# A change to a kernel

A Trainium2 kernel in Tile. Each change is traced through the code before it is run; then its result is given, and at the end why.

## The inputs

From the reference program:

~~~python
D_MODEL = 1024
BATCH = 1
SEQ = 256
DEPTH = 2
CHUNK = 64
N_MEM = 256
ROPE_THETA = 10000.0
LN_EPS = 1e-5
POOL_GROUPS = 4
POOL_GROUP_DIM = 128
POOL_WINDOWS = (2, 4, 8, 16)
POOL_WIDTH = POOL_GROUPS * POOL_GROUP_DIM
ATT_HEADS = 8
ATT_HEAD_DIM = 64
ATT_WIDTH = ATT_HEADS * ATT_HEAD_DIM
IDX_HEADS = 8
IDX_HEAD_DIM = 64
TOPK_MAX = 256
Q_BLOCK = 128
MEM_HEADS = 4
MEM_HEAD_DIM = 128
MEM_WIDTH = MEM_HEADS * MEM_HEAD_DIM
N_BRANCH = 3
BRANCH_WIDTH = 512
IN_WIDTHS = (POOL_WIDTH, ATT_WIDTH, ATT_WIDTH, ATT_WIDTH, IDX_HEADS * IDX_HEAD_DIM,
             IDX_HEAD_DIM, IDX_HEADS, MEM_WIDTH, N_BRANCH * D_MODEL)
D_IN = sum(IN_WIDTHS)
N_EXPERTS = 16
N_GROUPS = 4
EXPERTS_PER_GROUP = N_EXPERTS // N_GROUPS
TOP_K_EXPERTS = 2
GROUP_SCORE_TOPK = 2
D_EXPERT = 512
MOE_BLOCK = 128
DN_ALPHA = (2 * DEPTH) ** 0.25
DN_BETA = (8 * DEPTH) ** -0.25
kernel_name = 'hybrid_pool_dsa_mem_moe_deepnorm'
_drawn_inputs = setup_inputs
def setup_inputs(seed: int = 0) -> dict:
    key = jax.random.key(seed)
    ks = jax.random.split(key, 20)
    f32 = jnp.float32
    nrm = lambda k, shape, scale: jax.random.normal(k, shape, f32) * scale
    return {
        'x': nrm(ks[0], (BATCH, SEQ, D_MODEL), 1.0),
        'mem': nrm(ks[1], (BATCH, N_MEM, D_MODEL), 1.0),
        'positions': jnp.broadcast_to(jnp.arange(SEQ, dtype=jnp.int32)[None], (BATCH, SEQ)),
        'w_in': nrm(ks[2], (DEPTH, D_MODEL, D_IN), D_MODEL ** -0.5),
        'b_in': nrm(ks[3], (DEPTH, D_IN), 0.02),
        'pool_w': nrm(ks[4], (DEPTH, POOL_GROUPS, POOL_GROUP_DIM, POOL_GROUP_DIM), POOL_GROUP_DIM ** -0.5),
        'pool_scale': 1.0 + nrm(ks[5], (DEPTH, POOL_WIDTH), 0.02),
        'w_mem_kv': nrm(ks[6], (DEPTH, D_MODEL, 2 * MEM_WIDTH), D_MODEL ** -0.5),
        'w_br': nrm(ks[7], (DEPTH, N_BRANCH, BRANCH_WIDTH, D_MODEL), DN_BETA * BRANCH_WIDTH ** -0.5),
        'w_out': nrm(ks[8], (DEPTH, D_MODEL, D_MODEL), DN_BETA * D_MODEL ** -0.5),
        'ln1_g': 1.0 + nrm(ks[9], (DEPTH, D_MODEL), 0.02),
        'ln1_b': nrm(ks[10], (DEPTH, D_MODEL), 0.02),
        'w_router': nrm(ks[11], (D_MODEL, N_EXPERTS), D_MODEL ** -0.5),
        'router_bias': nrm(ks[12], (N_EXPERTS,), 0.01),
        'w1': nrm(ks[13], (DEPTH, N_EXPERTS, D_MODEL, D_EXPERT), D_MODEL ** -0.5),
        'w3': nrm(ks[14], (DEPTH, N_EXPERTS, D_MODEL, D_EXPERT), D_MODEL ** -0.5),
        'w2': nrm(ks[15], (DEPTH, N_EXPERTS, D_EXPERT, D_MODEL), DN_BETA * D_EXPERT ** -0.5),
        'ln2_g': 1.0 + nrm(ks[16], (DEPTH, D_MODEL), 0.02),
        'ln2_b': nrm(ks[17], (DEPTH, D_MODEL), 0.02),
    }
def setup_inputs(seed=0):
    import zlib
    import numpy as np
    out = dict(_drawn_inputs(seed))
    spreads = {}
    factors = {'b_in': 3.962, 'pool_scale': 6.046}
    for name, (base, spread) in spreads.items():
        noise = np.random.default_rng([zlib.crc32(name.encode()), seed]).standard_normal(out[name].shape)
        drawn = base * np.exp(spread * noise) if base else spread * noise
        out[name] = __import__('jax').numpy.asarray(drawn.astype(out[name].dtype))
    for name, factor in factors.items():
        out[name] = (out[name] * factor).astype(out[name].dtype)
    return out
~~~

## The kernel

This version passes the check below. Parts that the changes do not touch are left out, as marked.

~~~python
import math
from contextlib import ExitStack
import numpy as np
import concourse.bacc as _bacc
import concourse.bass as bass
import concourse.tile as tile
from concourse import mybir
from concourse.bass_utils import run_bass_kernel_spmd
F32 = mybir.dt.float32
F32R = mybir.dt.float32r
BF = mybir.dt.bfloat16
I32 = mybir.dt.int32
U32 = mybir.dt.uint32
AF = mybir.ActivationFunctionType
OP = mybir.AluOpType
AX = mybir.AxisListType
PSUM = bass.MemoryType.PSUM
D = 1024
T = 256
NL = 2
NE = 16
CAP = 64
ALPHA = float((2 * NL) ** 0.25)
EPS = 1e-5
WINDOWS = (2, 4, 8, 16)
LOOK = 2
BACK = 2.0
POLL = 2
GLIM = 2.6
VLIM = 1.0
TOL = 0.0
HOOK = None
C_ID, C_RK, C_I4, C_SGN, C_INVF, C_N = 0, 128, 192, 196, 197, 198
P_BC, P_PS, P_LN, P_RB, P_N = 0, 90, 98, 162, 178
L_WR, L_FIX, L_ONE, L_TRI, L_N = 0, 128, 192, 320, 448
B_IQ, B_Q, B_K, B_MQ, B_U, B_G, B_IKW, NB = 0, 4, 8, 12, 16, 20, 44, 45
class Clock:
    WAIT = 0.15
    SAME = {"P": 0.0, "V": 0.12, "A": 0.12, "G": 0.12}
    def __init__(self):
        self.c = {e: 0.0 for e in "PVAG"}
        self.w, self.r, self.banks, self.psum = {}, {}, {}, set()
    @staticmethod
    def _key(a):
        ap = a.ap
        lo = a.offset % ap[0][0]
        return a.tensor.name, lo, lo + sum((c - 1) * st for st, c in ap[1:]) + 1
    @staticmethod
    def _size(a):
        n = 1
        for _, c in a.ap[1:]:
            n *= c
        return n
    def when(self, a, e):
        n, lo, hi = self._key(a)
        return max([t + (self.WAIT if by != e else self.SAME[e]) for l, h, t, by in self.w.get(n, ()) if l < hi and lo < h], default=0.0)
    def now(self, e):
        return max(self.c[e], self.c["P"])
    def alloc(self, tag, bufs, t):
        b = self.banks.setdefault(tag, [None] * bufs)
        old = b[-bufs]
        n = t.tensor.name
        b.append(n)
        self.psum.add(n)
        self.w[n] = [(0, 1 << 20, self.r.get(old, 0.0), "")]
        return t
    def bank(self, tag, k):
        b = self.banks.get(tag)
        if b is None:
            return 0.0
        bufs = {"pj": 2, "at": 4, "tr": 2}[tag]
        return max(self.r.get(b[len(b) - bufs + i], 0.0) for i in range(k))
# ... lines 73 to 89 left out
    def add(self, e, outs, ins, kind):
        t = self.c[e]
        for a in ins + outs:
            t = max(t, self.when(a, e))
        t += self.cost(e, outs, ins, kind)
        self.c[e] = t
        for a in ins:
            n = a.tensor.name
            self.r[n] = max(self.r.get(n, 0.0), t)
        for a in outs:
            n, lo, hi = self._key(a)
            self.w[n] = [x for x in self.w.get(n, ()) if not (lo <= x[0] and x[1] <= hi)] + [(lo, hi, t, e)]
class Engine:
    def __init__(self, eng, key, clock):
        self.eng, self.key, self.clock = eng, key, clock
    def __getattr__(self, kind):
        f = getattr(self.eng, kind)
        def call(*args, **kw):
            aps = [a for a in args if hasattr(a, "tensor")]
            outs = [kw[k] for k in ("out", "accum_out") if k in kw]
            if "out" not in kw:
                outs.insert(0, aps.pop(0))
            ins = aps + [v for k, v in kw.items() if k not in ("out", "accum_out") and hasattr(v, "tensor")]
            self.clock.add(self.key, outs, ins, kind)
            r = f(*args, **kw)
            if HOOK is not None:
                HOOK(r, self.key, self.clock.c[self.key], outs[0].tensor.name)
            return r
        return call
def body(tc, out, xT, xtok, memT, pos, cst, par, lay, pw, vb, lnr, wi, wik, wm, wb, wo, w1, w3, w2):
# ... lines 120 to 122 left out
    V, S, G, PE = (Engine(e, k, clk) for e, k in ((nc.vector, "V"), (nc.scalar, "A"), (nc.gpsimd, "G"), (nc.tensor, "P")))
    ctx.enter_context(tc.manual_schedule())
    cp = ctx.enter_context(tc.tile_pool(name="cp", bufs=1))
    slots = ctx.enter_context(tc.tile_pool(name="slots", bufs=1))
    sm = ctx.enter_context(tc.tile_pool(name="sm", bufs=2))
    ps = ctx.enter_context(tc.tile_pool(name="ps", bufs=2, space=PSUM))
    def pj(name):
        return clk.alloc("pj", 2, ps.tile([128, 512], F32, name=name, tag="pj", bufs=2))
    def at(name):
        return clk.alloc("at", 4, ps.tile([128, 512], F32, name=name, tag="at", bufs=4))
    def tr(name):
        return clk.alloc("tr", 2, ps.tile([128, 512], F32, name=name, tag="tr", bufs=2))
    NH = 24
    fl_ = [f"H{i}" for i in range(NH)]
    held = {}
    stream = []
    live = {}
    nxt = [0]
    limit = [0]
    def take(name, shape, dt=F32):
        assert fl_, (name, sorted(held))
        h = fl_.pop(0)
        held[name] = h
        return slots.tile(shape, dt, name=name, tag=h)
    def again(slot, name, shape, dt=F32):
        return slots.tile(shape, dt, name=name, tag=held[slot])
    def pump():
        while nxt[0] < len(stream) and fl_ and len(live) < limit[0]:
            key, shape, src = stream[nxt[0]]
            t = take("ck_" + "_".join(map(str, key)), shape)
            if key == (NL - 1, "w2", NE // 2 - 1, 3):
                for n in range(2):
                    nc.sync.dma_start(t[:, 4 * n:4 * n + 4], src[:, 4 * n:4 * n + 4])
            else:
                nc.sync.dma_start(t, src)
            live[key] = t
            nxt[0] += 1
    def free(*names):
        for n in names:
            fl_.append(held.pop(n))
        pump()
    def ring(n):
        limit[0] = n
        pump()
    def get(*key):
        return live[key]
    def done(*key):
        live.pop(key)
        free("ck_" + "_".join(map(str, key)))
    def done_as(name, *key):
        live.pop(key)
        held[name] = held.pop("ck_" + "_".join(map(str, key)))
    def plan(l):
        def add(key, src, c):
            stream.append(((l,) + key, [128, src.shape[-1] // c, c], src.rearrange("p (k c) -> p k c", c=c)))
# ... lines 178 to 180 left out
        for nm in order:
# ... lines 182 to 204 left out
    C = cp.tile([128, C_N], F32, name="C")
    P = cp.tile([128, P_N], F32, name="P")
    xt = cp.tile([128, 2, D], F32, name="xt")
    ident = C[:, C_ID:C_ID + 128]
    tri = cp.tile([128, 128], BF, name="tri")
    ones = cp.tile([128, 128], BF, name="ones")
    half = cp.tile([128, 2], F32, name="half")
    gs8 = cp.tile([128, 2, 8], F32, name="gs8")
    Z = {}
    def bc1(a, n):
        return a.rearrange("p (o k) -> p o k", o=1).broadcast_to([128, n, a.shape[-1]])
    def bcl(a, n):
        return a.rearrange("p (k o) -> p k o", o=1).broadcast_to([128, a.shape[-1], n])
    def bias(l, b):
        return P[:, P_BC + l * NB + b:P_BC + l * NB + b + 1]
    def ln_col(l, w, k):
        o = P_LN + (l * 4 + w) * 8 + k
        return P[:, o:o + 1]
# ... lines 223 to 241 left out
    def chain(g):
        chains.append([g, None])
    def flag(*names):
        return False, lambda: all(n in flags for n in names)
    def rdy(*aps, bank=None, n=1, e="P"):
        return True, lambda: (all(clk.when(a, e) <= clk.now(e) + (e != "P") * TOL for a in aps)
                              and (bank is None or clk.bank(bank, n) + clk.WAIT <= clk.now(e)))
    deferred = []
    def run_deferred():
        while deferred:
            deferred.pop(0)()
    def unit(view, a, b, fn):
        queue.append((first.pop() if first else split(view, a, b), fn))
        run_deferred()
        if len(queue) > LOOK:
            step()
    def step():
        (h, lo), fn = queue.pop(0)
        fn(h, lo)
        run_chains()
    def flush():
        while queue:
            run_deferred()
            step()
        run_deferred()
    def settle(upto=None):
        while chains and upto not in flags:
            n = len(chains), clk.c["P"]
            run_chains()
            if (len(chains), clk.c["P"]) == n:
                k = [c[1] for c in chains]
                run_chains(True)
                if k == [c[1] for c in chains]:
                    assert queue
                    flush()
    def split_x(raw, nm):
        hi = take(nm + "_h", [128, 8, 256], F32R)
        lo = take(nm + "_l", [128, 8, 256], F32R)
        for q in range(4):
            qs = slice(2 * q, 2 * q + 2)
            S.copy(hi[:, qs], raw[:, qs])
            V.tensor_tensor(lo[:, qs], raw[:, qs], hi[:, qs].bitcast(F32), op=OP.subtract)
        return hi, lo
    nsplit = [0]
    nmm = [0]
    def split(view, a, b):
        t = again(f"sp{nsplit[0] % 3}", "wsp", [128, 2, 1024], F32R)
        hi = t[:, 0, 0:a * b].rearrange("p (a b) -> p a b", b=b)
        lo = t[:, 1, 0:a * b].rearrange("p (a b) -> p a b", b=b)
        S.copy(hi, view)
        nsplit[0] += 1
        fast = clk.c["G"] + 2.3 < clk.c["P"] + GLIM and clk.c["V"] > clk.c["P"] + VLIM
        (G if fast else V).tensor_tensor(lo, view, hi.bitcast(F32), op=OP.subtract)
        return hi, lo
    def mm3(p, ah, al, bh, bl, first, last):
        PE.matmul(p, ah, bh, start=first, stop=False)
        PE.matmul(p, ah, bl, start=False, stop=False)
        PE.matmul(p, al, bh, start=False, stop=last)
        nmm[0] += 1
        if not last and nmm[0] % POLL == 0:
            run_chains()
    def unit_cm(l, nm, i, c, x, evac, m=128, last=False):
        ck = get(l, nm, i)
        def fn(h, lo):
            p = pj(nm)[0:m, 0:256]
            for k in range(8):
                mm3(p, h[:, k], lo[:, k], x[0][:, k], x[1][:, k], k == 0, k == 7)
            evac(p)
        unit(ck[:, :, c * m:(c + 1) * m], 8, m, fn)
        if last:
            done(l, nm, i)
    def units_cm4(l, nm, x, evac, which=(0, 1)):
        for i in which:
            for c in range(2):
                def ev(p, b=2 * i + c):
                    evac(b, p)
                    if b == 3:
                        flags[nm] = 1
                unit_cm(l, nm, i, c, x, ev, last=c == 1)
    def units_tm(l, nm, x, evac):
        for hf in range(2):
# ... lines 323 to 340 left out
    def swaps(s, t):
        for a, b in ((0, 32), (32, 0), (64, 96), (96, 64)):
            if a < 64:
                S.copy(s[a:a + 32], t[b:b + 32])
            else:
                V.tensor_copy(s[a:a + 32], t[b:b + 32])
                yield
    def rotate(t, s, nb):
        G.tensor_tensor(s, s, bc1(Z["sin"], nb), op=OP.mult)
        V.tensor_tensor(t, t, bc1(Z["cos"], nb), op=OP.mult)
        yield rdy(s, e="V")
        V.tensor_tensor(t, t, s, op=OP.add)
    def rstd_of(mv, meanwhile=None):
        ve = sm.tile([128, 2], F32, name="ve", tag="ve")
        y = sm.tile([128, 2], F32, name="yn", tag="yn")
        z = sm.tile([128, 2], F32, name="zn", tag="zn")
# ... lines 357 to 361 left out
        V.tensor_tensor(z, y, y, op=OP.mult)
        V.tensor_tensor(z, z, ve, op=OP.mult)
        V.scalar_tensor_tensor(y, z, 1.5, y, op0=OP.add, op1=OP.mult)
        return y
    def load_gb(l, w):
        gb = take("gb", [128, 2, D])
        o = (l * 4 + w) * D
        nc.gpsimd.dma_start(gb, bass.AP(tensor=lnr.tensor, offset=lnr.offset + o, ap=[[0, 128], [D, 2], [1, D]]))
        return gb
    def row_pairs(nm, lhs, rhs, i):
        K = 128 * (i + 1)
        done_ = {}
        def box(h):
            if h % 4 == 0:
                for d in range(2):
                    done_[h + d] = at(nm).rearrange("p (a k) -> p a k", k=256)
                for hh in range(h, h + 4):
                    r = slice((hh % 2) * 64, (hh % 2) * 64 + 64)
                    PE.matmul(done_[h + hh % 2][:, (hh - h) // 2, 0:K], lhs[r, hh // 2, i * 128:(i + 1) * 128], rhs(r, hh),
                              start=True, stop=True)
            return done_[h]
        return box
    def spread(l, w, hf):
        p = tr("ln")
        for kk in range(4):
            PE.transpose(p[:, kk * 128:(kk + 1) * 128], ln_col(l, w, 4 * hf + kk).broadcast_to([128, 128]), ident)
        return p
    def warm(n):
        p = at("warm")
        for i in range(n):
            PE.matmul(p.rearrange("p (a b) -> p a b", b=128)[:, 0:2], ones, bc1(ones, 2), start=True, stop=True)
# ... lines 393 to 432 left out
    def begin_layer(l):
        if l:
            for i in range(3):
                held[f"sp{i}"] = fl_.pop(0)
        return {"mkv": take("mkv", [128, 2, 4, 256])}
    def begin_aux():
        for a in ("aux", "aux2", "aux3"):
            Z[a] = take(a, [128, 2048])
# ... lines 441 to 444 left out
    for hf in range(2):
# ... lines 446 to 448 left out
    live[key] = ck
# ... lines 450 to 459 left out
    rc = cp.tile([128, 2], F32, name="rc")
# ... lines 461 to 472 left out
    for hf in range(2):
# ... lines 474 to 480 left out
    X = {"x": x0}
# ... lines 482 to 497 left out
    def mk_units(l, mem, mkv, which=(0, 1)):
        units_cm4(l, "mk", mem, lambda c, p: S.copy(mkv[:, 0, c], p), which)
    for l in range(NL):
        E = ahead
        def mem_units():
            mem = E["mem"]
            mkv = E["mkv"]
            if l == 0:
                mk_units(l, mem, mkv)
            mvv = mkv[:, 1].rearrange("p (i a) t -> p i (a t)", i=2)
            units_tm(l, "mv", mem, lambda i, hf, p: S.copy(mvv[:, i, hf * 256:(hf + 1) * 256], p))
# ... lines 509 to 525 left out
        iw = sm.tile([128, 2, 8], F32, name="iw", tag="iw", bufs=1)
        bmask = [aux[:, 512 + 256 * i:768 + 256 * i] for i in range(2)]
        def c_index():
# ... lines 529 to 547 left out
            for i in range(2):
                K = 128 * (i + 1)
# ... lines 550 to 569 left out
                for r in range(8):
                    m8 = sm.tile([128, 8], F32, name="m8", tag="m8")
# ... lines 572 to 590 left out
        def c_att():
# ... lines 592 to 594 left out
            for i in range(2):
                K = 128 * (i + 1)
                nk = i + 1
                mx = sm.tile([128, 8], F32, name="mx", tag="mx")
                nm = sm.tile([128, 8], F32, name="nm", tag="nm")
                su = sm.tile([128, 8], F32, name="su", tag="su")
# ... lines 601 to 650 left out
        def c_mem():
# ... lines 652 to 660 left out
            for i in range(2):
                ts_ = slice(i * 128, (i + 1) * 128)
                mx = sm.tile([128, 4], F32, name="mmx", tag="mmx")
                nm = sm.tile([128, 4], F32, name="mnm", tag="mnm")
                su = sm.tile([128, 4], F32, name="msu", tag="msu")
# ... lines 666 to 739 left out
        wc = sm.tile([128, 32], F32, name="wc", tag="wc", bufs=1)
# ... lines 741 to 757 left out
        def ev_bias(t, b0):
            return lambda c, p: S.activation(t[:, c], p, AF.Identity, bias=bias(l, b0 + c))
        units_cm4(l, "iq", x, ev_bias(iq, B_IQ))
        def ev(p):
            S.activation(ikw, p, AF.Identity, bias=bias(l, B_IKW)[0:72])
            flags["ikw"] = 1
# ... lines 764 to 784 left out
        def gate(n, c):
            b = 3 * c + n
            return gt[b // 8][:, b % 8]
# ... lines 788 to 808 left out
                    def ev(p, n=n, c=2 * cp_ + c):
                        raw = "att" not in flags or "memo" not in flags
                        S.activation(gate(n, c), p, AF.Identity if raw else AF.Sigmoid, bias=bias(l, B_G + 8 * n + c))
                        if raw:
                            raws.append(3 * c + n)
# ... lines 814 to 816 left out
        def begin_wb():
            free("x_h", "x_l", "aux", "aux3")
            mg.append(take("mg_0", [128, 2, 4, 256], F32R))
            ring(13)
# ... lines 821 to 824 left out
            def wb_mm(h, lo, n, k0):
                p = (pj("wb") if n < 2 else tr("wb"))[:, 0:256]
                for k in range(4):
                    mm3(p, h[:, k0 + k], lo[:, k0 + k], brs[n][:, 0, k], brs[n][:, 1, k], k == 0, k == 3)
                return p
# ... lines 830 to 853 left out
                def fin():
                    h, lo = mg[c // 4][:, 0, c % 4], mg[c // 4][:, 1, c % 4]
                    S.copy(h, m)
                    V.tensor_tensor(lo, m, h.bitcast(F32), op=OP.subtract)
# ... lines 858 to 861 left out
        st = sm.tile([128, 2, 4, 6], F32, name="st", tag="st")
# ... lines 863 to 915 left out
        mv = sm.tile([128, 2, 2], F32, name="mvar", tag="mvar")
        for i in range(2):
            V.bn_aggr(mv[:, i], st[:, i])
        nm = sm.tile([128, 2], F32, name="nmean", tag="mnm")
        nb = sm.tile([128, 2], F32, name="nb", tag="msu")
        lt = sm.tile([128, 2, 16], F32, name="lt", tag="r_lt", bufs=1)
        def centred():
            V.tensor_scalar(nm, mv[:, :, 0], -1.0, None, op0=OP.mult)
            for i in range(2):
                V.scalar_tensor_tensor(lt[:, i], wc[:, 0:16], nm[:, i:i + 1], lg[i], op0=OP.mult, op1=OP.add)
# ... lines 926 to 928 left out
        def rt(shape, name, dt=F32):
            return sm.tile(shape, dt, name=name, tag="r_" + name, bufs=1)
# ... lines 931 to 933 left out
        V.tensor_tensor(nb, nm, y, op=OP.mult)
# ... lines 935 to 973 left out
        V.tensor_scalar(mb, val, float(np.float32(2.0e38)), None, op0=OP.is_equal)
# ... lines 975 to 977 left out
        PE.matmul(rk[:, 16:32], tri, mb[:, 1], start=False, stop=True)
        PE.matmul(rk[:, 32:48], ones, mb[:, 0], start=True, stop=False)
        PE.matmul(rk[:, 32:48], ones, mb[:, 1], start=False, stop=True)
        rkv = rk[:, 0:48].rearrange("p (i e) -> p i e", e=16)
        rkm = rt([128, 2, 16], "rkm")
        V.scalar_tensor_tensor(rkm, mb, -1024.0, rkv[:, 0:2], op0=OP.mult, op1=OP.add)
        XG = [take("xg", [128, 8, 256])]
        gsl = rt([128, 8], "gsl")
        Gt = rt([128, 2, 16], "Gt")
        Go = rt([128, 2, 16], "Go")
        fl = rt([1, 1], "fl", I32)
        PT, PQ = {}, {}
        ppt = []
        def slot():
            if not ppt:
                t = again("ppt", "ppt", [128, 4, 2, 256], F32R)
                ppt.extend(t[:, i] for i in range(4))
            ppt.append(ppt.pop(0))
            return ppt[-1]
        def onehot(qd):
            if qd == 0:
                Pq = sm.tile([128, 2, 256], F32R, name="Pq", tag="pq", bufs=1)
            else:
                Pq = slot()
            PQ[qd] = Pq
            for i in range(2):
                V.tensor_tensor(Pq[:, i].rearrange("p (e r) -> p e r", r=64), bc1(C[:, C_RK:C_RK + 64], 4),
                                bcl(rkm[:, i, 4 * qd:4 * qd + 4], 64), op=OP.is_equal)
        def gather(qd, c0=0, c1=8):
            Pq = PQ[qd]
            if qd == 1:
                XG[0] = again("xg", "xg", [128, 8, 256])
            xg = XG[0]
            for c in range(c0, c1):
                o = (tr("gx") if c % 2 == 0 else pj("gx"))[:, 0:256]
                for i in range(2):
                    for hl in range(2):
                        PE.matmul(o, nh[hl][:, i, c * 128:(c + 1) * 128], Pq[:, i],
                                  start=i == 0 and hl == 0, stop=i == 1 and hl == 1)
                if (c < 4 if qd == 0 else c % 2 == 0):
                    S.activation(xg[:, c], o, AF.Identity, bias=ln_col(l, 1, c), scale=ln_col(l, 0, c))
                else:
                    V.tensor_scalar(xg[:, c], o, ln_col(l, 0, c), ln_col(l, 1, c), op0=OP.mult, op1=OP.add)
        def gates_moe():
            tmp = rt([128, 2, 16], "tmp")
            V.tensor_tensor(tmp, mb, sco, op=OP.mult)
            ws = rt([128, 2], "ws")
            V.tensor_reduce(ws, tmp, axis=AX.X, op=OP.add)
            V.reciprocal(ws, ws)
            V.tensor_tensor(Gt, tmp, bcl(ws, 16), op=OP.mult)
            V.scalar_tensor_tensor(Go, rkv[:, 0:2], float(CAP), Gt, op0=OP.is_ge, op1=OP.mult)
            cm = rt([128, 1], "cm")
            V.tensor_reduce(cm, rkv[:, 2], axis=AX.X, op=OP.max)
            V.tensor_scalar(fl, cm[0:1], float(CAP), None, op0=OP.is_gt)
        def placement(qd):
            Pq = PQ.pop(qd)
            p = tr("gs")
            for jj in range(2):
                for i in range(2):
                    PE.matmul(p[:, jj * 16:(jj + 1) * 16], Pq[:, i, jj * 128:(jj + 1) * 128].bitcast(F32), Gt[:, i],
                              start=i == 0, stop=i == 1)
            for jj in range(2):
                j = 2 * qd + jj
                V.tensor_copy(gsl[0:64, j:j + 1], p[0:64, jj * 16 + 2 * j:jj * 16 + 2 * j + 1])
                V.tensor_copy(gsl[64:128, j:j + 1], p[64:128, jj * 16 + 2 * j + 1:jj * 16 + 2 * j + 2])
            p = tr("pt")
            for jj in range(2):
                for i in range(2):
                    PE.transpose(p[:, jj * 256 + i * 128:jj * 256 + (i + 1) * 128],
                                 Pq[:, i, jj * 128:(jj + 1) * 128].bitcast(F32), ident)
            t = slot()
            V.tensor_copy(t, p.rearrange("p (j t) -> p j t", t=256))
            PT[qd] = t
        def overflow():
            v_ = nc.values_load(fl[0:1, 0:1], min_val=0, max_val=1)
            with tc.If(v_ > 0):
                xo = again("xg", "xo", [128, 8, 256])
                for k in range(8):
                    p = tr("oxt")
                    for i in range(2):
                        PE.matmul(p[:, i * 128:(i + 1) * 128], nh[0][:, i, k * 128:(k + 1) * 128].bitcast(F32),
                                  ident, start=True, stop=False)
                        PE.matmul(p[:, i * 128:(i + 1) * 128], nh[1][:, i, k * 128:(k + 1) * 128].bitcast(F32),
                                  ident, start=False, stop=True)
                    V.tensor_scalar(xo[:, k], p[:, 0:256], ln_col(l, 0, k), ln_col(l, 1, k), op0=OP.mult, op1=OP.add)
                for e in range(NE):
                    yo = [at("yo") for _ in range(4)]
                    for f in range(4):
                        wt = again("yt", "wt", [128, 2, 8, 128])
                        fs = slice(f * 128, (f + 1) * 128)
                        j, a = e // 2, e % 2
                        for i, w in enumerate((w1, w3)):
                            nc.sync.dma_start(wt[:, i].rearrange("p (q k) c -> p q k c", k=2),
                                              w[l, j].rearrange("p (q e k c) -> p q e k c", q=4, e=2, k=2)[:, :, a, :, fs])
                        ph = [pj("oh1"), pj("oh3")]
                        for w in range(2):
                            for k in range(8):
                                PE.matmul(ph[w][:, 0:256], wt[:, w, k], xo[:, k], start=k == 0, stop=k == 7)
                        w2t = again("yt", "w2t", [128, 1280])
                        ht = w2t[:, 1024:1280]
                        S.activation(ht, ph[0][:, 0:256], AF.Silu)
                        V.tensor_tensor(ht, ht, ph[1][:, 0:256], op=OP.mult)
                        o = 2048 * f + 1024 * a
                        parts = [(0, o, 1024)]
                        if j == NE // 2 - 1:
                            parts = [(0, 2048 * (f // 2) + 1024 * a + 512 * (f % 2), 512)]
                            if l + 1 < NL:
                                parts += [(256 * q, 2048 * q + 1024 * a + 256 * f, 256) for q in (2, 3)]
                            else:
                                parts += [(512, 4096 + 1024 * a + 256 * f, 256)]
                                parts += [(768 + 128 * n, 6144 + 1024 * n + 512 * a + 128 * f, 128) for n in range(2)]
                        for d, o, n in parts:
                            nc.sync.dma_start(w2t[:, d:d + n], w2[l, j, :, o:o + n])
                        for i in range(2):
                            for hf in range(2):
                                PE.matmul(yo[2 * i + hf], ht[:, i * 128:(i + 1) * 128], w2t[:, hf * 512:(hf + 1) * 512],
                                          start=f == 0, stop=f == 3)
                    for i in range(2):
                        for hf in range(2):
                            xs = xt[:, i, hf * 512:(hf + 1) * 512]
                            V.scalar_tensor_tensor(xs, yo[2 * i + hf], Go[:, i, e:e + 1], xs, op0=OP.mult, op1=OP.add)
        st2 = sm.tile([128, 2, 4, 6], F32, name="st2", tag="st")
        def combine_part(j, yt, a, b, bank=tr):
            for i in range(2):
                p = bank("cb")[:, 0:b - a]
                sel = PT[j // 2][:, j % 2, i * 128:(i + 1) * 128]
                if l + 1 == NL and j == NE // 2 - 1:
                    PE.matmul(p, sel.bitcast(F32), yt[:, 0, a:b].bitcast(F32), start=True, stop=True)
                else:
                    for hl in range(2):
                        PE.matmul(p, sel, yt[:, hl, a:b], start=hl == 0, stop=hl == 1)
                xs = xt[:, i, a:b]
                if j == 0:
                    V.scalar_tensor_tensor(xs, xs, ALPHA, p, op0=OP.mult, op1=OP.add)
                else:
                    V.tensor_tensor(xs, xs, p, op=OP.add)
        def combine(j, yt):
            for hf in range(2):
                combine_part(j, yt, hf * 512, hf * 512 + 512)
        def stats(a, b):
            for q in range(a // 256, b // 256):
                for i in range(2):
                    V.bn_stats(st2[:, i, q], xt[:, i, q * 256:q * 256 + 256])
        def early_mem(j):
            return j == NE // 2 - 1 and l + 1 < NL
        onehot(0)
        for i in range(2):
            V.tensor_scalar(xt[:, i, 512:], xt[:, i, 512:], mv[:, i, 0:1], y[:, i:i + 1], op0=OP.subtract, op1=OP.mult)
            V.tensor_tensor(nh[1][:, i, 512:], xt[:, i, 512:], nh[0][:, i, 512:].bitcast(F32), op=OP.subtract)
        gather(0, 0, 4)
        free("aux2")
        ring(NH if l + 1 == NL else NH - 3)
        prev = None
        for j in range(NE // 2):
# ... lines 1132 to 1145 left out
            for nm in ("w1", "w3"):
# ... lines 1147 to 1151 left out
                for q in range(4):
                    for kk in range(2):
                        k = 2 * q + kk
                        for a in range(2):
                            o = jj * 128 + a * 64
                            PE.matmul(p[a * 64:(a + 1) * 64], XG[0][:, k, o:o + 64], get(l, nm, j, q)[:, 2 * a + kk],
                                      start=k == 0, stop=k == 7)
                    if j == 0 and q == 3:
                        done_as("hs" if nm == "w1" else "ppt", l, nm, j, q)
                    else:
                        done(l, nm, j, q)
                    if early and nm == "w3" and q % 2:
                        step()
                    if j == 0 and nm == "w1" and q == 1:
                        gather(0, 4, 8)
                        gates_moe()
                hp[nm] = p
                if nm == "w1":
                    hs = again("hs", "hs", [128, 4, 512])
                    S.activation(hs[:, 0], p, AF.Silu)
            V.tensor_tensor(hs[:, 1], hs[:, 0], hp["w3"], op=OP.mult)
            if prev is not None:
                combine_part(*prev, 0, 512)
            else:
                placement(0)
            def affine(hf):
                g_, b_ = spread(l, 0, hf), spread(l, 1, hf)
                for i in range(2):
                    xs = xt[:, i, hf * 512:hf * 512 + 512]
                    V.tensor_tensor(xs, xs, g_, op=OP.mult)
                    V.tensor_tensor(xs, xs, b_, op=OP.add)
            def rest():
                if jj == 0 and j:
                    placement(qd)
                if j == 0:
                    onehot(1)
                    affine(0)
                if prev is not None:
                    combine_part(*prev, 512, 1024, at)
                if j == 1:
                    overflow()
                if jj == 1 and qd < 3:
                    gather(qd + 1)
                    if qd < 2:
                        onehot(qd + 2)
            if early:
                rest()
            if j == NE // 2 - 1:
                free("xg")
                if early:
                    begin_aux()
# ... lines 1203 to 1205 left out
                    mk_units(l + 1, mem_hl, ahead["mkv"], (1,))
            p = at("ht")
            for f in range(4):
                PE.transpose(p[:, f * 128:(f + 1) * 128], hs[:, 1, f * 128:(f + 1) * 128], ident)
            S.copy(hs[:, 2], p)
            if not early:
                rest()
            hT = hs[:, 2].rearrange("p (f s) -> p f s", s=128)
            if j == NE // 2 - 1:
                yt = take("yt7", [128, 2, D], F32R)
            if j == 0:
                ring(NH if l + 1 == NL else NH - 6)
            def scaled(p, a, b):
                if tail:
                    S.activation(yt[:, 0, a:b].bitcast(F32), p, AF.Copy, scale=gsl[:, j:j + 1])
                    return
                S.activation(yt[:, 0, a:b], p, AF.Copy, scale=gsl[:, j:j + 1])
                V.scalar_tensor_tensor(yt[:, 1, a:b], p, gsl[:, j:j + 1], yt[:, 0, a:b].bitcast(F32),
                                       op0=OP.mult, op1=OP.subtract)
            if j < NE // 2 - 1:
                yp = [pj("y"), pj("y")]
                for f in range(4):
                    for hf in range(2):
                        for a in range(2):
                            PE.matmul(yp[hf][a * 64:(a + 1) * 64], hT[:, f, a * 64:(a + 1) * 64],
                                      get(l, "w2", j, f)[:, a, hf * 512:(hf + 1) * 512], start=f == 0, stop=f == 3)
                    if j == 0 and f == 3:
                        done_as("yt", l, "w2", j, f)
                    else:
                        done(l, "w2", j, f)
                yt = again("yt", "yt", [128, 2, D], F32R)
                for hf in range(2):
                    scaled(yp[hf], hf * 512, hf * 512 + 512)
                if j == 0:
                    affine(1)
                prev = (j, yt)
                if "gb" in held:
                    gb = again("gb", "gb", [128, 2, D])
                    for w in range(2):
                        for hf in range(2):
                            S.copy(gb[:, w, hf * 512:hf * 512 + 512], spread(l, 2 + w, hf))
                continue
            pieces = [(0, 512), (512, 768)] + ([(768, 896), (896, 1024)] if tail else [(768, 1024)])
            for n, (lo_, hi_) in enumerate(pieces):
                p = (at if n >= 2 else pj)("y")[:, 0:hi_ - lo_]
                for f in range(4):
                    q = f // 2 if n == 0 else min(n, 2) + 1
                    for a in range(2):
                        w = get(l, "w2", j, q)
                        if n == 0:
                            w = w[:, 4 * a + 2 * (f % 2):4 * a + 2 * (f % 2) + 2].rearrange("p k c -> p (k c)")
                        elif hi_ - lo_ == 128:
                            w = w[:, 4 * (n - 2) + 2 * a + f // 2, 128 * (f % 2):128 * (f % 2) + 128]
                        else:
                            w = w[:, 4 * a + f]
                        PE.matmul(p[a * 64:(a + 1) * 64], hT[:, f, a * 64:(a + 1) * 64], w, start=f == 0, stop=f == 3)
                    if f % 2 == 1 and n == 0 or f == 3 and n and hi_ % 256 == 0:
                        done(l, "w2", j, q)
                scaled(p, lo_, hi_)
                if n == 1:
                    combine_part(j, yt, 0, 512)
                    stats(0, 512)
                if n == 2 and tail:
                    combine_part(j, yt, 512, 768)
                    stats(512, 768)
            free("hs", "yt")
            if l + 1 == NL:
                free("ppt")
        mv2 = sm.tile([128, 2, 2], F32, name="mvar2", tag="mvar")
        nb2 = sm.tile([128, 2], F32, name="nb2", tag="msu")
        last = NE // 2 - 1
        def finish_stats():
            for i in range(2):
                V.bn_aggr(mv2[:, i], st2[:, i])
            y2 = rstd_of(mv2)
            V.scalar_tensor_tensor(nb2, mv2[:, :, 0], -1.0, y2, op0=OP.mult, op1=OP.mult)
            return y2
        if l + 1 < NL:
            def next_x(l=l, yt=yt):
                for q in (2, 3):
                    yield rdy(yt[:, 1, q * 256:q * 256 + 256], bank="tr", n=2)
                    combine_part(last, yt, q * 256, q * 256 + 256)
                    stats(q * 256, q * 256 + 256)
                free("yt7", "ppt")
                gb = load_gb(l, 2)
                y2 = finish_stats()
                yield rdy(y2)
                V.tensor_scalar(xt[:, 0], xt[:, 0], mv2[:, 0, 0:1], y2[:, 0:1], op0=OP.subtract, op1=OP.mult)
                S.activation(xt[:, 1], xt[:, 1], AF.Identity, bias=nb2[:, 1:2], scale=y2[:, 1:2])
                xr = take("xraw", [128, 8, 256])
                hi = take("x_h", [128, 8, 256], F32R)
                lo = take("x_l", [128, 8, 256], F32R)
                def parts(k):
                    qs = slice(k - 1, k + 1)
                    S.copy(hi[:, qs], xr[:, qs])
                    V.tensor_tensor(lo[:, qs], xr[:, qs], hi[:, qs].bitcast(F32), op=OP.subtract)
                for k2 in range(4):
                    yield rdy(xt, bank="at")
                    p = at("xtr").rearrange("p (k t) -> p k t", t=256)
                    for kk in range(2):
                        for i in range(2):
                            k = 2 * k2 + kk
                            PE.transpose(p[:, kk, i * 128:(i + 1) * 128], xt[:, i, k * 128:(k + 1) * 128], ident)
                    k = 2 * k2
                    S.activation(xr[:, k], p[:, 0], AF.Identity, bias=ln_col(l, 3, k), scale=ln_col(l, 2, k))
                    V.tensor_scalar(xr[:, k + 1], p[:, 1], ln_col(l, 2, k + 1), ln_col(l, 3, k + 1), op0=OP.mult, op1=OP.add)
                    if k2:
                        parts(2 * k2 - 1)
                parts(7)
                X["x"] = (hi, lo)
                free("xraw")
                flags["x"] = 1
                for i in range(2):
                    for o, op in ((0, OP.mult), (1, OP.add)):
                        yield True, lambda t=clk.c["P"] + 9.0: clk.c["P"] >= t
                        G.tensor_tensor(xt[:, i], xt[:, i], gb[:, o], op=op)
                free("gb")
            chain(next_x())
        else:
            combine_part(last, yt, 768, 896)
            combine_part(last, yt, 896, 1024, at)
            stats(768, 1024)
            y2 = finish_stats()
            def block(i, hf):
                return xt[:, i, hf * 512:hf * 512 + 512], gb[:, 0, hf * 512:hf * 512 + 512], gb[:, 1, hf * 512:hf * 512 + 512]
            def store(i, hf):
                nc.sync.dma_start(out[0, i * 128:(i + 1) * 128, hf * 512:(hf + 1) * 512], block(i, hf)[0])
            for i, hf in ((1, 0), (0, 1), (1, 1)):
                xs = block(i, hf)[0]
                S.activation(xs, xs, AF.Identity, bias=nb2[:, i:i + 1], scale=y2[:, i:i + 1])
            for i, hf, e in ((0, 0, None), (1, 0, G), (0, 1, V), (1, 1, V)):
                xs, g_, b_ = block(i, hf)
# ... lines 1338 to 1346 left out
def constants():
    c = np.zeros((128, C_N), np.float32)
    p = np.arange(128)
    c[:, C_ID:C_ID + 128] = np.eye(128)
    c[:, C_RK:C_RK + 64] = np.arange(64) - 1024
    c[:, C_I4:C_I4 + 4] = np.arange(4)
    c[:, C_SGN] = np.where(p % 64 < 32, -1.0, 1.0)
    inv = (10000.0 ** (-np.arange(32) / 32.0)).astype(np.float32)
    c[:, C_INVF] = inv[p % 32]
    return c
def layer_constants(w_router):
    c = np.zeros((128, L_N), np.float32)
    p = np.arange(128)
    c[:, L_WR:L_WR + 128] = kmajor(w_router)
    t = np.arange(16)
    for g, w in enumerate(WINDOWS):
        c[:, L_FIX + 16 * g:L_FIX + 16 * g + 16] = (np.float32(w) / np.minimum(t + 1, w).astype(np.float32))
    c[:, L_ONE:L_ONE + 128] = 1.0
    c[:, L_TRI:L_TRI + 128] = p[:, None] < p[None, :]
    return c
def kmajor(w):
    return np.ascontiguousarray(w.reshape(-1, 128, w.shape[-1]).transpose(1, 0, 2)).reshape(128, -1)
def kernel(x, mem, positions, w_in, b_in, pool_w, pool_scale, w_mem_kv, w_br, w_out, ln1_g, ln1_b,
           w_router, router_bias, w1, w3, w2, ln2_g, ln2_b):
    A = lambda a: np.asarray(a)
    x, mem, w_in, b_in = A(x), A(mem), A(w_in), A(b_in)
    w_mem_kv, w_br, w_out, w1, w3, w2 = A(w_mem_kv), A(w_br), A(w_out), A(w1), A(w3), A(w2)
# ... lines 1374 to 1410 left out
    last = arr["w2"][:, -1]
# ... lines 1412 to 1415 left out
    aps = {n: nc.dram_tensor(n, a.shape, mybir.dt.from_np(a.dtype), kind="ExternalInput").ap() for n, a in arr.items()}
    o = nc.dram_tensor("out_0_dram", (1, T, D), F32, kind="ExternalOutput").ap()
# ... lines 1418 to 1422 left out
~~~

## The check

Each version is built for the chip and then run in the instruction-level simulator with its race detector on. The run must end, and the outputs must be finite and agree with the reference within bounds. A version can fail by a data race, a semaphore race, a deadlock, NaN or inf, wrong values, a read of memory that it has not written, or a refusal by the build. The simulator fills memory that was never written with NaN and refuses most reads of bytes that still belong to an earlier tile. Tile gives a tile its slot at its first write; tiles of one tag take their slots in the order in which the code first writes them, while other ready work may be reordered; a deadlock over slots is found when the kernel is built.

## Change 1, to the kernel above

~~~diff
--- before.py
+++ after.py
@@ -987,19 +987,12 @@
         Go = rt([128, 2, 16], "Go")
         fl = rt([1, 1], "fl", I32)
         PT, PQ = {}, {}
-        ppt = []
+        ppt = [sm.tile([128, 2, 256], F32R, name="Pq", tag="pq", bufs=1)]
         def slot():
-            if not ppt:
-                t = again("ppt", "ppt", [128, 4, 2, 256], F32R)
-                ppt.extend(t[:, i] for i in range(4))
             ppt.append(ppt.pop(0))
             return ppt[-1]
         def onehot(qd):
-            if qd == 0:
-                Pq = sm.tile([128, 2, 256], F32R, name="Pq", tag="pq", bufs=1)
-            else:
-                Pq = slot()
-            PQ[qd] = Pq
+            Pq = PQ[qd] = slot()
             for i in range(2):
                 V.tensor_tensor(Pq[:, i].rearrange("p (e r) -> p e r", r=64), bc1(C[:, C_RK:C_RK + 64], 4),
                                 bcl(rkm[:, i, 4 * qd:4 * qd + 4], 64), op=OP.is_equal)
@@ -1009,7 +1002,7 @@
                 XG[0] = again("xg", "xg", [128, 8, 256])
             xg = XG[0]
             for c in range(c0, c1):
-                o = (tr("gx") if c % 2 == 0 else pj("gx"))[:, 0:256]
+                o = (tr if c % 2 == 0 else at)("gx")[:, 0:256]
                 for i in range(2):
                     for hl in range(2):
                         PE.matmul(o, nh[hl][:, i, c * 128:(c + 1) * 128], Pq[:, i],
@@ -1063,17 +1056,17 @@
                 for e in range(NE):
                     yo = [at("yo") for _ in range(4)]
                     for f in range(4):
-                        wt = again("yt", "wt", [128, 2, 8, 128])
+                        wt = again("hs", "wt", [128, 2, 8, 128])
                         fs = slice(f * 128, (f + 1) * 128)
                         j, a = e // 2, e % 2
                         for i, w in enumerate((w1, w3)):
-                            nc.sync.dma_start(wt[:, i].rearrange("p (q k) c -> p q k c", k=2),
+                            nc.gpsimd.dma_start(wt[:, i].rearrange("p (q k) c -> p q k c", k=2),
                                               w[l, j].rearrange("p (q e k c) -> p q e k c", q=4, e=2, k=2)[:, :, a, :, fs])
                         ph = [pj("oh1"), pj("oh3")]
                         for w in range(2):
                             for k in range(8):
                                 PE.matmul(ph[w][:, 0:256], wt[:, w, k], xo[:, k], start=k == 0, stop=k == 7)
-                        w2t = again("yt", "w2t", [128, 1280])
+                        w2t = again("hs", "w2t", [128, 1280])
                         ht = w2t[:, 1024:1280]
                         S.activation(ht, ph[0][:, 0:256], AF.Silu)
                         V.tensor_tensor(ht, ht, ph[1][:, 0:256], op=OP.mult)
@@ -1087,7 +1080,7 @@
                                 parts += [(512, 4096 + 1024 * a + 256 * f, 256)]
                                 parts += [(768 + 128 * n, 6144 + 1024 * n + 512 * a + 128 * f, 128) for n in range(2)]
                         for d, o, n in parts:
-                            nc.sync.dma_start(w2t[:, d:d + n], w2[l, j, :, o:o + n])
+                            nc.gpsimd.dma_start(w2t[:, d:d + n], w2[l, j, :, o:o + n])
                         for i in range(2):
                             for hf in range(2):
                                 PE.matmul(yo[2 * i + hf], ht[:, i * 128:(i + 1) * 128], w2t[:, hf * 512:(hf + 1) * 512],
@@ -1098,22 +1091,25 @@
                             V.scalar_tensor_tensor(xs, yo[2 * i + hf], Go[:, i, e:e + 1], xs, op0=OP.mult, op1=OP.add)
         st2 = sm.tile([128, 2, 4, 6], F32, name="st2", tag="st")
         def combine_part(j, yt, a, b, bank=tr):
+            o = a if j == NE // 2 - 1 else 0
             for i in range(2):
                 p = bank("cb")[:, 0:b - a]
                 sel = PT[j // 2][:, j % 2, i * 128:(i + 1) * 128]
-                if l + 1 == NL and j == NE // 2 - 1:
-                    PE.matmul(p, sel.bitcast(F32), yt[:, 0, a:b].bitcast(F32), start=True, stop=True)
+                if yt.dtype == F32:
+                    PE.matmul(p, sel.bitcast(F32), yt[:, 0, a:b], start=True, stop=True)
                 else:
                     for hl in range(2):
-                        PE.matmul(p, sel, yt[:, hl, a:b], start=hl == 0, stop=hl == 1)
+                        PE.matmul(p, sel, yt[:, hl, o:o + b - a], start=hl == 0, stop=hl == 1)
                 xs = xt[:, i, a:b]
                 if j == 0:
                     V.scalar_tensor_tensor(xs, xs, ALPHA, p, op0=OP.mult, op1=OP.add)
                 else:
                     V.tensor_tensor(xs, xs, p, op=OP.add)
-        def combine(j, yt):
-            for hf in range(2):
-                combine_part(j, yt, hf * 512, hf * 512 + 512)
+        def scaled(j, yt, p, a, b):
+            S.activation(yt[:, 0, a:b], p, AF.Copy, scale=gsl[:, j:j + 1])
+            if yt.dtype == F32R:
+                V.scalar_tensor_tensor(yt[:, 1, a:b], p, gsl[:, j:j + 1], yt[:, 0, a:b].bitcast(F32),
+                                       op0=OP.mult, op1=OP.subtract)
         def stats(a, b):
             for q in range(a // 256, b // 256):
                 for i in range(2):
@@ -1157,7 +1153,11 @@
                             PE.matmul(p[a * 64:(a + 1) * 64], XG[0][:, k, o:o + 64], get(l, nm, j, q)[:, 2 * a + kk],
                                       start=k == 0, stop=k == 7)
                     if j == 0 and q == 3:
-                        done_as("hs" if nm == "w1" else "ppt", l, nm, j, q)
+                        done_as("hs" if nm == "w1" else "yt", l, nm, j, q)
+                        if nm == "w3":
+                            yt = again("yt", "yt", [128, 4, 512], F32R)
+                            ppt.extend(yt[:, i].rearrange("p (i t) -> p i t", t=256) for i in (2, 3))
+                            ppt.append(ppt.pop(0))
                     else:
                         done(l, nm, j, q)
                     if early and nm == "w3" and q % 2:
@@ -1167,12 +1167,14 @@
                         gates_moe()
                 hp[nm] = p
                 if nm == "w1":
-                    hs = again("hs", "hs", [128, 4, 512])
-                    S.activation(hs[:, 0], p, AF.Silu)
-            V.tensor_tensor(hs[:, 1], hs[:, 0], hp["w3"], op=OP.mult)
-            if prev is not None:
-                combine_part(*prev, 0, 512)
-            else:
+                    hs = again("hs", "hs", [128, 2, 512])
+                    sil, hid = hs[:, 0], hs[:, 1]
+                    S.activation(sil, p, AF.Silu)
+                    if prev is not None:
+                        combine_part(prev[0], yt, 0, 512)
+                        scaled(prev[0], yt, prev[1], 0, 512)
+            V.tensor_tensor(sil, sil, hp["w3"], op=OP.mult)
+            if prev is None:
                 placement(0)
             def affine(hf):
                 g_, b_ = spread(l, 0, hf), spread(l, 1, hf)
@@ -1184,16 +1186,13 @@
                 if jj == 0 and j:
                     placement(qd)
                 if j == 0:
-                    onehot(1)
                     affine(0)
                 if prev is not None:
-                    combine_part(*prev, 512, 1024, at)
-                if j == 1:
-                    overflow()
-                if jj == 1 and qd < 3:
+                    combine_part(prev[0], yt, 512, 1024, at)
+                if jj == 0 and qd < 3:
+                    onehot(qd + 1)
+                if jj == 1 and 0 < qd < 3:
                     gather(qd + 1)
-                    if qd < 2:
-                        onehot(qd + 2)
             if early:
                 rest()
             if j == NE // 2 - 1:
@@ -1206,22 +1205,15 @@
                     mk_units(l + 1, mem_hl, ahead["mkv"], (1,))
             p = at("ht")
             for f in range(4):
-                PE.transpose(p[:, f * 128:(f + 1) * 128], hs[:, 1, f * 128:(f + 1) * 128], ident)
-            S.copy(hs[:, 2], p)
+                PE.transpose(p[:, f * 128:(f + 1) * 128], sil[:, f * 128:(f + 1) * 128], ident)
+            S.copy(hid, p)
             if not early:
                 rest()
-            hT = hs[:, 2].rearrange("p (f s) -> p f s", s=128)
+            hT = hid.rearrange("p (f s) -> p f s", s=128)
             if j == NE // 2 - 1:
-                yt = take("yt7", [128, 2, D], F32R)
+                y7 = take("yt7", [128, 2, D], F32 if tail else F32R)
             if j == 0:
-                ring(NH if l + 1 == NL else NH - 6)
-            def scaled(p, a, b):
-                if tail:
-                    S.activation(yt[:, 0, a:b].bitcast(F32), p, AF.Copy, scale=gsl[:, j:j + 1])
-                    return
-                S.activation(yt[:, 0, a:b], p, AF.Copy, scale=gsl[:, j:j + 1])
-                V.scalar_tensor_tensor(yt[:, 1, a:b], p, gsl[:, j:j + 1], yt[:, 0, a:b].bitcast(F32),
-                                       op0=OP.mult, op1=OP.subtract)
+                ring(NH if l + 1 == NL else NH - 5)
             if j < NE // 2 - 1:
                 yp = [pj("y"), pj("y")]
                 for f in range(4):
@@ -1229,16 +1221,14 @@
                         for a in range(2):
                             PE.matmul(yp[hf][a * 64:(a + 1) * 64], hT[:, f, a * 64:(a + 1) * 64],
                                       get(l, "w2", j, f)[:, a, hf * 512:(hf + 1) * 512], start=f == 0, stop=f == 3)
-                    if j == 0 and f == 3:
-                        done_as("yt", l, "w2", j, f)
-                    else:
-                        done(l, "w2", j, f)
-                yt = again("yt", "yt", [128, 2, D], F32R)
-                for hf in range(2):
-                    scaled(yp[hf], hf * 512, hf * 512 + 512)
+                    done(l, "w2", j, f)
+                scaled(j, yt, yp[0], 0, 512)
                 if j == 0:
                     affine(1)
-                prev = (j, yt)
+                if j == 1:
+                    overflow()
+                    gather(1)
+                prev = (j, yp[1])
                 if "gb" in held:
                     gb = again("gb", "gb", [128, 2, D])
                     for w in range(2):
@@ -1261,16 +1251,16 @@
                         PE.matmul(p[a * 64:(a + 1) * 64], hT[:, f, a * 64:(a + 1) * 64], w, start=f == 0, stop=f == 3)
                     if f % 2 == 1 and n == 0 or f == 3 and n and hi_ % 256 == 0:
                         done(l, "w2", j, q)
-                scaled(p, lo_, hi_)
+                scaled(j, y7, p, lo_, hi_)
                 if n == 1:
-                    combine_part(j, yt, 0, 512)
+                    combine_part(j, y7, 0, 512)
                     stats(0, 512)
                 if n == 2 and tail:
-                    combine_part(j, yt, 512, 768)
+                    combine_part(j, y7, 512, 768)
                     stats(512, 768)
-            free("hs", "yt")
-            if l + 1 == NL:
-                free("ppt")
+        free("hs")
+        if l + 1 == NL:
+            free("yt")
         mv2 = sm.tile([128, 2, 2], F32, name="mvar2", tag="mvar")
         nb2 = sm.tile([128, 2], F32, name="nb2", tag="msu")
         last = NE // 2 - 1
@@ -1281,12 +1271,12 @@
             V.scalar_tensor_tensor(nb2, mv2[:, :, 0], -1.0, y2, op0=OP.mult, op1=OP.mult)
             return y2
         if l + 1 < NL:
-            def next_x(l=l, yt=yt):
+            def next_x(l=l, y7=y7):
                 for q in (2, 3):
-                    yield rdy(yt[:, 1, q * 256:q * 256 + 256], bank="tr", n=2)
-                    combine_part(last, yt, q * 256, q * 256 + 256)
+                    yield rdy(y7[:, 1, q * 256:q * 256 + 256], bank="tr", n=2)
+                    combine_part(last, y7, q * 256, q * 256 + 256)
                     stats(q * 256, q * 256 + 256)
-                free("yt7", "ppt")
+                free("yt7", "yt")
                 gb = load_gb(l, 2)
                 y2 = finish_stats()
                 yield rdy(y2)
@@ -1322,8 +1312,8 @@
                 free("gb")
             chain(next_x())
         else:
-            combine_part(last, yt, 768, 896)
-            combine_part(last, yt, 896, 1024, at)
+            combine_part(last, y7, 768, 896)
+            combine_part(last, y7, 896, 1024, at)
             stats(768, 1024)
             y2 = finish_stats()
             def block(i, hf):
~~~

### Trace

1. The hunks in diff order.
- `ppt`/`slot`/`onehot`: a ring that starts with the "pq" tile A; all one-hots come from `slot()`.
- `gather`: odd chunks move from tag "pj" (2 banks) to "at" (4 banks).
- `overflow`: `wt`, `w2t` move to the "hs" slot; their DMAs move to `nc.gpsimd`.
- `combine_part`: column offset `o`, dtype test; `scaled` takes `j, yt`.
- j=0, q=3: the w3 chunk slot becomes "yt", [128,4,512] F32R; rows 2, 3 (B, C) join the ring.
- `hs` shrinks to [128,2,512]; the first-half combine and second-half `scaled` of pair j-1 follow the Silu.
- `rest`: `onehot(qd+1)` at jj=0, `gather` only for 0<qd<3.
- `y7`, `ring(NH - 5)`.
- After w2: `scaled(j, yt, yp[0], 0, 512)`, at j=1 `overflow()` and `gather(1)`, `prev = (j, yp[1])`.
- Tail: `y7` names, `free("hs")`, `free("yt")`.

2. Does the ring overwrite a live tile? The definitions of `qd`, `jj`, `early`, `tail` are left out; the printed uses fit qd=j//2, jj=j%2. `onehot(0)` takes A. At j=0 the ring becomes [A,B,C], rotated to [B,C,A].
- j=0: `placement(0)` reads A, writes PT0=B; `onehot(1)` writes C.
- j=1: `gather(1)` reads C.
- j=2: after the Silu, `combine_part(1,...,0,512)` reads B. `placement(1)` reads C, PT1=A. `combine_part(1,...,512,1024)` reads B, then `onehot(2)` writes B.
- j=3: `gather(2)` reads B.
- j=4: `placement(2)` PT2=C; pair 3 reads A; `onehot(3)` writes A afterwards.
- j=5: `gather(3)` reads A. j=6: PT3=B; pair 5 reads C; j=7 and `next_x` read B.
Each overwrite follows the last traced read, and "yt" is freed after the final combine. The ring is sound.

3. Is the right half of `yt` combined? `yt` takes 4×512×4 = 8192 bytes per partition, as much as the old [128,2,1024] F32R tile. For j<7, `o=0`. Trip j=0 writes half 0 into `yt[:,0:2,0:512]`; trip 1 reads it for xt columns 0:512, overwrites it from `yp[1]` with `gsl[:,0]`, and `rest()` reads it for columns 512:1024 before `scaled(1,...)`. Trip 7 handles pair 6 the same way. For j=7, `o=a` indexes `y7`. `affine(0)` and `affine(1)` in trip 0 precede the ALPHA combines of trip 1, and `overflow()` follows both. The arithmetic order holds.

4. Do the "pj" banks suffice? `yp[1]` of trip j-1 stays live into trip j. The w1 accumulator's allocation is left out; if it is "pj", it takes the bank of `yp[0]`, released by `scaled`, and the w3 accumulator takes the bank of `yp[1]` after the new `scaled`, which precedes the w3 matmuls. At j=0 the w1 accumulator plus `yp` never exceed what earlier reads release. `gather(1)` uses "tr" and "at" only, each tile read at once. No cycle in these places.

5. Does `overflow()` still get its banks at the new position? It now runs after `scaled(1, yt, yp[0], 0, 512)` and before `prev = (j, yp[1])`. `yp[1]` is read only in trip 2 by `scaled(prev[0], yt, prev[1], 0, 512)`, traced after the `tc.If` block. Inside the block: `ph = [pj("oh1"), pj("oh3")]`, tag "pj", `bufs=2`.
- e=0, f=0: `oh1` takes the bank of `yp[0]`, written by 8 matmuls.
- `oh3` is written next (w=1) and needs a bank. One bank holds `yp[1]`, released only in trip 2; the other holds `oh1`.

6. Is `oh1` released before `oh3` is written? Its only reader is `S.activation(ht, ph[0][:, 0:256], AF.Silu)`; `oh3` is not an input there. But the output `ht` lies in `w2t = again("hs", "w2t", ...)`, whose tag `held["hs"]` belongs to `slots`, a pool with `bufs=1`. That slot holds `wt` until all its readers finish, and the `oh3` matmuls read `wt[:, 1, k]`. The chain: `oh3` write needs the bank of `oh1`; its release needs the Silu; the Silu is the first write of `w2t` and needs the "hs" slot; that slot needs `wt` released; that needs the `oh3` matmuls. The cycle is closed and reordering cannot open it.

7. Can the bank of `yp[1]` break the cycle by an early `scaled(1, yt, yp[1])`? That instruction overwrites `yt[:,0,0:512]`, so it follows `combine_part(1, yt, 0, 512)`, which reads that region. Its matmuls write "tr" tiles, and the block's `oxt` tiles of that tag are first written earlier in the trace, so it depends on the block. An `If` block is also scheduled as one unit, not interleaved with outside instructions. The bank stays held through the whole block. In the passing version, `overflow()` ran in `rest()` of j=1, after both accumulators had been read and with both `yp` already consumed by `scaled`, so both banks were free. That the flag `fl` may be 0 at run time does not matter: slots are assigned when the block is built.

8. Remaining places in the block. `wt` on "hs": `hid` was last read by the w2 matmuls of trip 1, and trip 2 makes a fresh `hs`; the size is 2×8×128×4 = 8192 bytes. `xo` on "xg": the w1/w3 matmuls of trip 1 are done, and `gather(1)` allocates a new `xg` after the block. The GpSimd DMAs copy fp32 DRAM to fp32 SBUF; the Trainium skill, "DMA: Bandwidth & Descriptors", lists plain direct DMAs from GpSimd as a supported path. `yo` takes four "at" banks; `ht` and the "cb" tiles of trip 1 were read earlier. None of these adds a fault.

9. In-place `V.tensor_tensor(sil, sil, hp["w3"])`: one SBUF input, one PSUM input, output identical to the first input. `hid` is written by `S.copy(hid, p)` before `hT` is read. In the tail, `y7` is F32, so `scaled` writes row 0 only and the F32 branch reads row 0 only.

10. `ring(NH - 5)`: one slot fewer is held ("ppt" is gone), matching the limit raised by one. `pump` checks `fl_`, while `take` asserts on it; the takes of `begin_aux` get the same margin as before. `free("hs")` once per layer matches `done_as("hs")`; "yt" is freed once per layer on either branch. The `early` definition and lines 1203 to 1205 are left out.

11. Weighing. The ring, the `yt` reuse and the slot counts close. The fault of steps 5 to 7 is certain on every schedule: with `yp[1]` live across `overflow()`, the block has one "pj" bank for two tiles, and `oh1`, `w2t`, `wt`, `oh3` wait on each other. It arises in layer 0 at j=1, during scheduling, before any simulation. The forecast is a slot deadlock found at build.

Verdict before the run: it deadlocks (chance of passing: 6 in 100).

### Result

The version deadlocked.

~~~text
DeadlockException: Deadlock detected!
Tile oh1_3572 (needed by I-3515, BassTileConditionalBlock from kernel.py::1046) is waiting for a slot of tag 'pj' of pool 'ps' (bufs=2); only 1 of that tag's slots is held (by y_3474), but this control-flow block can't start until as many are free as its body uses.
If the tiles on a line above must be live at the same time, raise bufs= for their tag or give some of them another tag.
  line 1408, in kernel: with tile.TileContext(nc) as tc:
~~~

## Trying a fix

Steps 5 to 7 found it. `y_3474`, the one held 'pj' slot, is `yp[1]` of trip 1; `oh1_3572` belongs to block I-3515 at line 1046, whose body uses both of the two slots. The two accumulators need banks of another tag.

~~~diff
--- before.py
+++ after.py
@@ -1063,5 +1063,5 @@
                             nc.gpsimd.dma_start(wt[:, i].rearrange("p (q k) c -> p q k c", k=2),
                                               w[l, j].rearrange("p (q e k c) -> p q e k c", q=4, e=2, k=2)[:, :, a, :, fs])
-                        ph = [pj("oh1"), pj("oh3")]
+                        ph = [tr("oh1"), tr("oh3")]
                         for w in range(2):
                             for k in range(8):
~~~

The block then uses no "pj" bank, so `yp[1]` may stay live across it. Its body needs two "tr" banks: each `oxt` tile is read at once, and the "tr" tiles traced earlier have readers ahead of the block. The four `yo` tiles fit "at". Remaining risks are the left-out lines and the moved GpSimd transfers inside the conditional, which the deadlock kept from running; these lower the odds moderately. Chance of passing: 77 in 100.

The patched version passed the check.

The passed check confirms that moving `ph` to "tr" cures the slot shortage, which is a matter of the build; the patched version was not run on a chip. Every part of the change stays. What it gives up is separate banks: `oh1` and `oh3` now share two with `oxt`, so the first accumulators wait for the last `oxt` reads. Whether `fl` made the block's body execute is not shown, so its GpSimd transfers and its matmuls into the "tr" banks are shown to build, not to run.

## Why change 1 failed

The deciding rule comes from the build's message: a control-flow block starts only when as many slots of a tag are free as its body uses. A live tile that the body does not use, with a reader that cannot run ahead of the block, counts against it throughout. Here that reader is `scaled(1, yt, yp[1], 0, 512)`, which step 7 ties to the block through the first-write order of tag "tr". Before the change, `overflow()` ran in `rest()`, ahead of trip 1's `yp` writes, and trip 0's `yp` had both been read, so the same `ph` line found its slots free.

On a chip. The build stops while the instructions are being ordered, so no program exists and nothing reaches a chip.

The trace in hindsight. Step 5's count, one free bank for two tiles while `yp[1]` is held, and step 7 decided it. Step 6 added an in-block cycle (`oh3`, Silu, `w2t`, `wt` on "hs") that follows from the code for a body left with one bank, but it is not what the message reports: the build stops at block entry, on `oh1`. So step 5 is false where `oh1` takes the bank of `yp[0]` and `oh3` is the first to wait, and step 11 is false where it names the mutual wait of `oh1`, `w2t`, `wt` and `oh3` as the fault: the block never started. The patched version keeps that "hs" sharing, harmless with two free banks. Steps 2, 4 and 10 rested on left-out lines (`qd`, `jj`, `early`, the w1/w3 accumulator's tag); the patched version's pass supports the ring, the `yt` reuse and `ring(NH - 5)` in the simulator only. For step 8's GpSimd DMAs it shows only that they build. Step 2 is false for the last layer where it says that "yt" is freed after the final combine: `free("yt")` is traced ahead of `combine_part(last, y7, 768, 896)` and `combine_part(last, y7, 896, 1024, at)`, which still read B through `PT[3]`. The kernel before the change freed "ppt" at the same point, and no printed line takes the slot again before those reads.

To carry over. When a change moves a `tc.If` block or defers the read of a tile past one, count per tag the tiles live across the block that its body does not use plus the slots its body uses, and compare the sum with `bufs`.
